# A change to a kernel

A Trainium2 kernel in raw Bass. Each change is traced through the code before it is run; then its result is given, and at the end why.

## The inputs

From the reference program:

~~~python
D_MODEL = 1024
BATCH = 1
SEQ = 512
DEPTH = 1
SSM_HEADS = 16
SSM_HEAD_DIM = 64
SSM_WIDTH = SSM_HEADS * SSM_HEAD_DIM
SSM_GROUPS = 2
SSM_STATE = 128
CONV_WIDTH = 4
CHUNK = 128
CONV_DIM = SSM_WIDTH + 2 * SSM_GROUPS * SSM_STATE
ATT_HEADS = 16
ATT_HEAD_DIM = 64
ATT_WIDTH = ATT_HEADS * ATT_HEAD_DIM
Q_BLOCK = 128
MIX_WIDTH = SSM_WIDTH + ATT_WIDTH
D_FF = 4 * D_MODEL
SPLITS = [SSM_WIDTH,
          SSM_WIDTH + CONV_DIM,
          SSM_WIDTH + CONV_DIM + SSM_HEADS,
          SSM_WIDTH + CONV_DIM + SSM_HEADS + ATT_WIDTH,
          SSM_WIDTH + CONV_DIM + SSM_HEADS + 2 * ATT_WIDTH,
          SSM_WIDTH + CONV_DIM + SSM_HEADS + 3 * ATT_WIDTH]
IN_COLS = SPLITS[-1] + ATT_HEADS
DEEPNORM_ALPHA = (2.0 * DEPTH) ** 0.25
DEEPNORM_BETA = (8.0 * DEPTH) ** -0.25
LN_EPS = 1e-5
RMS_EPS = 1e-5
HEAD_DIM = 64
N_Q_HEADS = 8
N_KV_HEADS = 2
Q_REP = N_Q_HEADS // N_KV_HEADS
ATTN_WIDTH = N_Q_HEADS * HEAD_DIM
KV_WIDTH = N_KV_HEADS * HEAD_DIM
WINDOW = 128
def setup_inputs(seed=0):
    out = dict(first_inputs(seed))
    for name, value in second_inputs(seed + 1).items():
        if name != "x":
            out[name + "_2"] = value
    return out
def setup_inputs(seed=0):
    import zlib
    import numpy as np
    out = dict(_drawn_inputs(seed))
    spreads = {}
    factors = {'conv_b': 6.241,
     'ln1_b': 2.981,
     'ln2_b': 3.117,
     'b_in_2': 3.012,
     'sinks_2': 50.595,
     'ln_v_g_2': 5.92,
     'ln_v_b_2': 25.869,
     'b_spatial_2': 4.199,
     'b_router_2': 3.664,
     'b_gate_2': 8.0,
     'b_up_2': 8.0,
     'b_down_2': 6.376,
     'ln2_b_2': 2.851,
     'b_out_2': 2.905}
    for name, (base, spread) in spreads.items():
        noise = np.random.default_rng([zlib.crc32(name.encode()), seed]).standard_normal(out[name].shape)
        drawn = base * np.exp(spread * noise) if base else spread * noise
        out[name] = __import__('jax').numpy.asarray(drawn.astype(out[name].dtype))
    for name, factor in factors.items():
        out[name] = (out[name] * factor).astype(out[name].dtype)
    return out
~~~

## The kernel

This version passes the check below. Parts that the changes do not touch are left out, as marked.

~~~python
from contextlib import ExitStack
import concourse.bass as bass
from concourse import mybir
F32 = mybir.dt.float32
BF16 = mybir.dt.bfloat16
I32 = mybir.dt.int32
U32 = mybir.dt.uint32
ALU = mybir.AluOpType
ACT = mybir.ActivationFunctionType
AX_X = mybir.AxisListType.X
P = 128
D = 1024
S = 512
T = S // P
KB = D // P
HALF = 512
# ... lines 17 to 30 left out
EXPERTS = 32
# ... lines 32 to 36 left out
CAP = 64
MAX_SLOTS = S * TOP_K // CAP + EXPERTS - 1
LIST = MAX_SLOTS + 1
MOST = S // CAP
SLOT = 4096
RING = 4
# ... lines 43 to 77 left out
class Weights:
# ... lines 79 to 91 left out
    def view(self, key):
# ... lines 93 to 95 left out
        at = (n % RING) * SLOT
# ... lines 97 to 102 left out
    def load(self, sp, keys):
        for key in keys:
# ... lines 105 to 112 left out
            at = (n % RING) * SLOT
# ... lines 114 to 123 left out
    def step(ins):
        count[0] += 1
        ins.then_inc(sem, 1)
        eng.wait_ge(sem, count[0])
    return step
def bc_mid(ap, n):
    return ap.unsqueeze(1).to_broadcast([ap.shape[0], n, ap.shape[-1]])
def bc_last(ap, n):
    return ap.unsqueeze(2).to_broadcast([ap.shape[0], ap.shape[-1], n])
# ... lines 133 to 137 left out
        def sb(name, shape, dt=F32):
            return ctx.enter_context(nc.sbuf_tensor(name, shape, dt))
        sem = G.sem
# ... lines 141 to 152 left out
        ps = G.ps
# ... lines 154 to 283 left out
def stage_streams(nc, A, G):
    with ExitStack() as ctx:
        def sb(name, shape, dt=F32):
            return ctx.enter_context(nc.sbuf_tensor(name, shape, dt))
        sem = G.sem
        ps = G.ps
# ... lines 290 to 300 left out
        rows = sb("sum_rows", [48, S])
# ... lines 302 to 381 left out
        def _(pe):
# ... lines 383 to 410 left out
            def sums():
# ... lines 412 to 415 left out
                for t in range(T):
                    at = slice(t * P, (t + 1) * P)
# ... lines 418 to 523 left out
def stage_mixer(nc, A, G):
# ... lines 525 to 528 left out
    with ExitStack() as ctx:
        def sb(name, shape, dt=F32):
            return ctx.enter_context(nc.sbuf_tensor(name, shape, dt))
        sem = G.sem
        ps = G.ps
# ... lines 534 to 653 left out
        def _(pe):
# ... lines 655 to 708 left out
            def ssm_in(n):
                c, g = n // 2, n % 2
                at = slice(c * P, (c + 1) * P)
# ... lines 712 to 778 left out
        def _(dve):
# ... lines 780 to 829 left out
            def ssm_out(n):
                c, g = n // 2, n % 2
                at = slice(c * P, (c + 1) * P)
# ... lines 833 to 881 left out
        def sem(x):
            return G.sem(f"{name}_{x}")
        self.nc, self.G, self.gain, self.shift = nc, G, gain, shift
        self.u_ok, self.var_ok, self.root_ok = sem("u_ok"), sem("var_ok"), sem("root_ok")
        self.normed, self.step, self.gain_in = sem("normed"), sem("step"), sem("gain_in")
# ... lines 887 to 895 left out
        nc, X = self.nc, self.G.X
# ... lines 897 to 907 left out
        nc, X = self.nc, self.G.X
# ... lines 909 to 913 left out
        nc, X = self.nc, self.G.X
# ... lines 915 to 920 left out
def stage_out(nc, A, G):
    with ExitStack() as ctx:
        def sb(name, shape, dt=F32):
            return ctx.enter_context(nc.sbuf_tensor(name, shape, dt))
        sem = G.sem
        ps = G.ps
# ... lines 927 to 929 left out
        sq_ok, added, ss_done, ss_read, rt_ok, r_ok, scaled = (sem(x) for x in (
            "sq_ok", "sq_added", "ss_done", "ss_read", "rms_root", "rms_ok", "scaled"))
        a_done, y_done, ya_ok, y_read, x_in, turned, h_ok = (sem(x) for x in (
# ... lines 933 to 967 left out
        def _(pe):
            def half(t, banks, k0, done):
# ... lines 970 to 1008 left out
        def _(dve):
# ... lines 1010 to 1028 left out
            gate = G.gate[:, 0, :].rearrange("p (h n) -> p h n", h=2)
# ... lines 1030 to 1094 left out
def stage_ffn(nc, A, G):
    with ExitStack() as ctx:
        def sb(name, shape, dt=F32):
            return ctx.enter_context(nc.sbuf_tensor(name, shape, dt))
        sem = G.sem
        ps = G.ps
# ... lines 1101 to 1135 left out
        def _(sp):
            ln.load(sp)
            G.W.upto(sp, G.W.index[("q2",)] + RING)
            sp.wait_ge(G.y_zeroed, 16 * (-(-(LIST - EXPERTS) * CAP // P)))
# ... lines 1140 to 1143 left out
        def _(act):
# ... lines 1145 to 1148 left out
            for g in range(FG):
                for j in range(2):
                    act.wait_ge(seven.done, seven.product(2 * g, "P1", j))
                    nc.scalar.copy(result("C21", j), bank(2 * g, "P1", j)).then_inc(seven.p1_kept, 1)
                for name in seven.ORDER if g == 0 else ():
                    for j in range(2):
                        act.wait_ge(seven.done, seven.product(1, name, j))
                        nc.scalar.copy(kept(name)[:, j, :], bank(1, name, j)).then_inc(seven.kept_act, 1)
            def copy_x(t):
                act.wait_ge(turned, t + 1)
                for half in range(2 if t < T - 1 else 1):
                    nc.scalar.copy(G.hT[:, 4 * half:4 * half + 4, t * P:(t + 1) * P],
                                   ps[:, 2 * (t % 2) + half, :].rearrange("p (k n) -> p k n", n=P)).then_inc(h_ok, 1)
# ... lines 1162 to 1170 left out
        def _(pe):
            def landed(f):
                for h in range(2):
                    G.W.wait(pe, (("up", "down")[f % 2], f // 2, h))
            def operands_ready(f, name):
                g = f // 2
                if name in ("P1", "P2" if f % 2 else "P3"):
                    G.W.wait(pe, (("up", "down")[f % 2], g, 0 if name == "P1" else 1))
# ... lines 1179 to 1201 left out
            def seven_products(f):
                for name in seven.ORDER:
                    operands_ready(f, name)
                    x, y = x_operand(f, seven.X_OF[name]), y_operand(f, seven.Y_OF[name])
                    for j in range(2):
# ... lines 1207 to 1212 left out
                        else:
                            for b in range(2):
                                at = (2 * j + b) * P
# ... lines 1216 to 1253 left out
        def _(dve):
# ... lines 1255 to 1262 left out
            def up(g):
# ... lines 1264 to 1266 left out
                for h in range(2):
                    G.W.wait(dve, ("up", g, h))
# ... lines 1269 to 1298 left out
            def down(g):
                f = 2 * g + 1
                y = lambda name: y_operand(f, name)
                def keep(*names):
                    for name in names if g else ():
                        for j in range(2):
                            rows = kept(name)[:, j, :]
                            dve.wait_ge(seven.done, seven.product(f, name, j))
                            seven.wait_kept(dve, g - 1, name, j)
                            nc.vector.tensor_tensor(rows, rows, bank(f, name, j), ALU.add).then_inc(seven.kept_dve, 1)
# ... lines 1309 to 1337 left out
            dve.wait_ge(ln.gain_in, 32)
            for t in range(T):
                x, mv = G.X[:, t, :], ln.mv
                for h in range(2):
                    n = 2 * t + h
                    at = slice(h * HALF, (h + 1) * HALF)
                    add(n)
                    dve.wait_ge(dn_read, n + 1)
                    nc.vector.tensor_tensor(out_rows(t, h), out_rows(t, h), G.gate[:, 1, at], ALU.mult).then_inc(gated, 1)
# ... lines 1347 to 1352 left out
                nc.vector.tensor_scalar(mv[:, t, 2:3], mv[:, t, 1:2], EPS, None, ALU.add).then_inc(ln.var_ok, 1)
                nc.vector.scalar_tensor_tensor(out=x, in0=x, scalar=mv[:, t, 0:1], in1=ln.gb[:, 0, :], op0=ALU.subtract,
                                               op1=ALU.mult).then_inc(ln.normed, 1)
                dve.wait_ge(ln.root_ok, t + 1)
# ... lines 1357 to 1361 left out
            nc.vector.tensor_copy(G.hT[:, 4:8, (T - 1) * P:], ps[:, 3, :].rearrange("p (k n) -> p k n", n=P)).then_inc(h_ok, 1)
def stage_second(nc, A, G):
    NB = 2 * T
    with ExitStack() as ctx:
        def sb(name, shape, dt=F32):
            return ctx.enter_context(nc.sbuf_tensor(name, shape, dt))
        sem = G.sem
        ps = G.ps
# ... lines 1370 to 1383 left out
        bsp = sb("b_spatial_cols", [P, 8])
        tb = sb("token_bias", [P, 1152])
# ... lines 1386 to 1391 stand in the diff
        q = {x: sem("s2_" + x) for x in names}
        iota_i = sb("iota_int", [P, P], I32)
        tok_i = sb("token_int", [P, T], I32)
        place_i = sb("rank_of_place_int", [P, EXPERTS], I32)
# ... lines 1396 to 1398 left out
        def _(sp):
            w = [(sinks[:], A["sinks_2"][0:1, :].to_broadcast([P, Q_HEADS])),
# ... lines 1401 to 1403 left out
                 (lnr[:, 0, :], A["ln_v_g_2"][0:1, :].to_broadcast([P, HALF])),
                 (lnr[:, 1, :], A["ln_v_b_2"][0:1, :].to_broadcast([P, HALF])),
                 (b_out[:], A["b_out_2"][0:1, :].to_broadcast([P, D]))]
            for dst, src in w:
                sp.dma_start(dst, src).then_inc(q["params"], 16)
            ln.load(sp)
# ... lines 1410 to 1415 stand in the diff
                             G.X[:, t, :]).then_inc(G.h_out, 16)
        @block.gpsimd
        def _(pool):
            nc.gpsimd.iota(iota_i[:], pattern=[[1, P]], base=0, channel_multiplier=0).then_inc(q["iota_ok"], 1)
            nc.gpsimd.iota(tok_i[:], pattern=[[P, T]], base=0, channel_multiplier=1).then_inc(q["iota_ok"], 1)
            nc.gpsimd.iota(place_i[:, 0:FIXED], pattern=[[1, FIXED]], base=EXPERTS - FIXED, channel_multiplier=0)\
# ... lines 1422 to 1427 left out
            for n in range(NB):
# ... lines 1429 to 1433 left out
                if n == NB - 2:
                    pool.wait_ge(q["gn_mid"], 1)
                    for i, op in ((0, ALU.mult), (1, ALU.add)):
                        nc.gpsimd.tensor_tensor(g[:], g[:], bc_mid(lnr[:, i, :], T), op).then_inc(q["gn_ok"], 1)
                        pool.wait_ge(q["gn_ok"], i + 1)
        @block.scalar
        def _(act):
# ... lines 1441 to 1469 left out
            for b in range(2):
                act.wait_ge(q["sgT_done"], 2 * b + 2)
                nc.scalar.copy(mixT[:, 4 + 2 * b + 1, :], ps[:, 4 + 2 * b + 1, :]).then_inc(q["sgT_ok"], 1)
            def copy_x(t):
                act.wait_ge(q["turned"], t + 1)
                for half in range(2 if t < T - 1 else 1):
                    nc.scalar.copy(G.hT[:, 4 * half:4 * half + 4, t * P:(t + 1) * P],
                                   ps[:, 4 + half, :].rearrange("p (k n) -> p k n", n=P)).then_inc(q["h_ok"], 1)
            ln.root(act, 0)
            ln.root(act, 1)
            copy_x(0)
            ln.root(act, 2)
# ... lines 1482 to 1487 stand in the diff
            G.W.wait(pe, ("q2",))
            w = G.W.view(("q2",))
            for j in range(4):
                for k in range(KB):
                    for a in range(2):
                        m = nc.tensor.matmul(ps[HEAD * a:HEAD * a + HEAD, j, :], w[:, k, 256 * a + HEAD * j:256 * a + HEAD * (j + 1)],
                                             G.hT[:, k, :], start=(k == 0), stop=(k == KB - 1))
# ... lines 1495 to 1561 left out
            def spatial_turned():
# ... lines 1563 to 1565 left out
                nc.tensor.transpose(ps[:, 7, 0:8], bsp_rows[:], G.ident[0:8, 0:8]).then_inc(q["wt_done"], 1)
# ... lines 1567 to 1600 left out
            def out(t):
                if t >= 2:
                    pe.wait_ge(q["y_read"], t - 1)
# ... lines 1604 to 1629 left out
            pe.wait_ge(G.router_in, 32)
            router(0)
            turn_x(1)
# ... lines 1633 to 1638 stand in the diff
        @block.vector
        def _(dve):
            table = chain(dve, q["table_ok"])
            dve.wait_ge(q["iota_ok"], 3 + PERIOD)
            nc.vector.tensor_copy(G.place[:], place_i[0:EXPERTS, :])
            table(nc.vector.tensor_copy(G.iota[:], iota_i[:]))
# ... lines 1645 to 1687 left out
            def spatial_weights():
                dve.wait_ge(q["wt_done"], 1)
                for h in range(2):
                    nc.vector.tensor_tensor(wspT[:, 4 * h:4 * h + 4, :], ps[:, 4 + h, :].rearrange("p (g n) -> p g n", n=P),
                                            bc_mid(G.tri[:], 4), ALU.mult).then_inc(q["wt_ok"], 1)
# ... lines 1693 to 1704 left out
            def gate_scaled():
                dve.wait_ge(q["groot_ok"], 1)
                step(nc.vector.reciprocal(gs[:, 3, :], gs[:, 2, :]))
                nc.vector.tensor_tensor(g3, g3, bc_last(gs[:, 3, :], HEAD), ALU.mult).then_inc(q["gn_mid"], 1)
# ... lines 1709 to 1745 left out
            def finish(t):
# ... lines 1747 to 1749 left out
                nc.vector.tensor_tensor(x2, x2, ps[:, 2 * (t % 2):2 * (t % 2) + 2, :], ALU.add).then_inc(q["y_read"], 1)
                dve.wait_ge(q["y_read"], t + 1)
# ... lines 1752 to 1754 left out
                nc.vector.tensor_scalar(mv[:, t, 2:3], mv[:, t, 1:2], EPS, None, ALU.add).then_inc(ln.var_ok, 1)
                nc.vector.scalar_tensor_tensor(out=x, in0=x, scalar=mv[:, t, 0:1], in1=ln.gb[:, 0, :], op0=ALU.subtract,
                                               op1=ALU.mult).then_inc(ln.normed, 1)
                dve.wait_ge(ln.root_ok, t + 1)
# ... lines 1759 to 1773 left out
            dve.wait_ge(ln.gain_in, 32)
# ... lines 1775 to 1777 left out
            dve.wait_ge(G.router_in, 32)
# ... lines 1779 to 1786 left out
def stage_route(nc, A, G):
    TK = T * TOP_K
    E = EXPERTS
    ctx = G.stage
    def sb(name, shape, dt=F32):
        return ctx.enter_context(nc.sbuf_tensor(name, shape, dt))
    sem = G.sem
    ps = G.ps
    X = G.experts
    top, idx, neg = G.top, G.top_at, G.neg_top
    iota, rank, steps, tok, tok2, upper, place = G.iota, G.rank, G.steps, G.tok, G.tok2, G.upper, G.place
# ... lines 1798 to 1802 left out
    mem = sb("members", [P, T, E])
    cmpn = sb("count_steps", [P, E, MOST - 1])
# ... lines 1805 to 1812 left out
    slothot = sb("slot_token_gate", [P, TK, 2, LIST])
    G.late_tiles = [colhot[:, 4 * n:4 * n + 4, :].rearrange("p a s -> p (a s)") for n in range(4)]
    G.late_tiles += [slothot[:, 4 * n:4 * n + 4].rearrange("p a b s -> p (a b s)") for n in range(4)]
    nrow = sb("slots_row", [P, E])
    key = sb("order_key", [E, E])
# ... lines 1818 to 1824 stand in the diff
    Z = sb("slot_places", [E, LIST])
    upto = sb("upto_row", [P, 2, E])
    sef = sb("slot_expertf", [P, LIST])
    new = sb("slot_new", [P, LIST])
    names = "step exp_ok mem_ok cnt_done hot_ok hot_used list_done".split()
    q = {x: sem("rt_" + x) for x in names}
    share = sb("gate_matrix", [P, T, E])
# ... lines 1832 to 1836 left out
    place_ok, tab_ok, before_ok, Z_ok, hop, list_ok = (sem("rt_" + x) for x in (
        "place_ok", "tab_ok", "before_ok", "slot_places_ok", "hop", "list_ok"))
    G.list_ok, G.list_done = list_ok, q["list_done"]
    G.share_turned = share_turned = sem("rt_share_turned")
# ... lines 1841 to 1852 stand in the diff
        pool.wait_ge(first_ids_ok, 1)
        nc.gpsimd.indirect_dma_start(X.xg[:], None, G.h_dram[:, :], bass.IndirectOffsetOnAxis(X.ids[:, 0:1], 0))\
# ... lines 1855 to 1876 stand in the diff
        m.then_inc(first_listed, 1)
        one = G.ones[0:E, :]
        pe.wait_ge(place_ok, 1)
        nc.tensor.matmul(ps[:, 6, 0:E], one, diag[:], start=True, stop=True).then_inc(hop, 1)
        pe.wait_ge(tab_ok, 1)
# ... lines 1882 to 1903 stand in the diff
        step = chain(dve, q["step"])
        nc.vector.memset(new[:, 0:1], 0.0)
        step(nc.vector.tensor_copy(idxf[:], idx[:, :, 0:TOP_K]))
        step(nc.vector.tensor_tensor(oh[:], bc_mid(iota[:, 0:E], TK), bc_last(idxf[:].rearrange("p t k -> p (t k)"), E),
# ... lines 1908 to 1914 stand in the diff
        step(nc.vector.tensor_tensor(first_at[:], ps[:, 1, 0:T * E].rearrange("p (t e) -> p t e", e=E)[:, :, 0], others[:],
# ... lines 1916 to 1923 stand in the diff
        step(nc.vector.tensor_scalar(nrow[:], nrow[:], 1.0, None, ALU.add))
        eye, numbers, own = G.ident[0:E, 0:E], iota[0:E, 0:E], tok[0:E, 0:1]
# ... lines 1926 to 1939 left out
        nc.vector.tensor_scalar(tab[:, 1, :], M[:], own, None, ALU.mult).then_inc(tab_ok, 1)
# ... lines 1941 to 1944 left out
        dve.wait_ge(hop, 1)
# ... lines 1946 to 1949 left out
        dve.wait_ge(hop, 2)
        nc.vector.tensor_copy(upto[:], ps[:, 7, 0:2 * E].rearrange("p (a e) -> p a e", e=E))
        step(nc.vector.tensor_copy(u_col[:], ps[0:E, 7, 2 * E:2 * E + 1]))
        nc.vector.tensor_scalar(Z[:], iota[0:E, 0:LIST], u_col[:, 0:1], None, ALU.is_ge).then_inc(Z_ok, 1)
# ... lines 1954 to 1962 left out
        dve.wait_ge(hop, 3)
# ... lines 1964 to 1968 left out
        for h in range(2):
            at = slice(8 * h, 8 * h + 8)
# ... lines 1971 to 1979 left out
        nc.vector.scalar_tensor_tensor(out=rowf[:], in0=sl[:], scalar=float(CAP), in1=col[:], op0=ALU.mult, op1=ALU.add)
        step(nc.vector.tensor_scalar(final[:], upto[:, 0, E - 1:E], -2.0, None, ALU.add))
        step(nc.vector.tensor_scalar(kept[:], sl[:], final[:, 0:1], float(2 * LIST * CAP), ALU.is_ge, ALU.mult))
        step(nc.vector.tensor_tensor(rowf[:], rowf[:], kept[:], ALU.add))
        nc.vector.tensor_scalar(G.choice_row[:], rowf[:], float(MAX_SLOTS * CAP), None, ALU.min)
        for m in range(2):
# ... lines 1986 to 1994 stand in the diff
        dve.wait_ge(q["list_done"], 1)
# ... lines 1996 to 2020 stand in the diff
        w = self.A[("w_gate_2", "w_up_2", "w_down_2")[m]][0]
# ... lines 2022 to 2039 stand in the diff
                self.load(sp, m, c, 0)
def stage_experts(nc, A, G):
    X = G.experts
    PARTS = X.PARTS
    ctx = G.stage
    def sb(name, shape, dt=F32):
        return ctx.enter_context(nc.sbuf_tensor(name, shape, dt))
    sem = G.sem
    ps = G.ps
# ... lines 2049 to 2051 left out
    gt, up, sg = (x.rearrange("p (k c) -> p k c", c=CAP) for x in G.late_tiles[3:6])
    hT, xTu = (x.rearrange("p (j n) -> p j n", n=P) for x in G.late_tiles[6:8])
# ... lines 2054 to 2060 stand in the diff
    final_hot = [G.hT[:, m, :] for m in range(2)]
    y_last = gate_tok
    away, final_at = sb("tile_starts", [P, T]), sb("final_token_at", [P, 2, T])
# ... lines 2064 to 2070 stand in the diff
    stats = sb("ln2b_stats", [P, T, 2, 6])
    mv = sb("ln2b_mv", [P, T, 4])
    gain_shift = G.hT[:, 4:8, :].rearrange("p (a k) s -> p a (k s)", a=2)
    moved = [sem(f"ex_gate_moved{c}") for c in range(PARTS)]
    used = [[sem(f"ex_{x}_used{c}") for c in range(PARTS)] for x in ("gate", "up", "down")]
# ... lines 2076 to 2091 left out
    def _(sp):
# ... lines 2093 to 2095 left out
        sp.wait_ge(G.list_ok, 1)
# ... lines 2097 to 2111 left out
        for a, name in enumerate(("ln2_g_2", "ln2_b_2")):
            sp.dma_start(gain_shift[:, a, :], A[name][0:1, :].to_broadcast([P, D])).then_inc(q["gain_in"], 16)
        for t in range(T):
            sp.wait_ge(q["scaled"], t + 1)
            sp.dma_start(A["out"][0, t * P:(t + 1) * P, :], G.X[:, t, :]).then_inc(q["out_done"], 16)
        sp.wait_ge(q["out_done"], 16 * T)
    @block.gpsimd
    def _(pool):
# ... lines 2120 to 2123 left out
        def gather(i):
            at = slice(i, i + 1) if isinstance(i, int) else bass.ds(i, 1)
            nc.gpsimd.tensor_copy(ids[:], G.slot_tokens[:, at]).then_inc(q["ids_ok"], 1)
# ... lines 2127 to 2138 left out
        pool.wait_ge(G.list_ok, 1)
        gather(1)
        last = loop(pool, body)
        before = pool.value_load(G.last_slot[0:1, 1:2], min_val=EXPERTS - 2, max_val=MAX_SLOTS - 2)
# ... lines 2143 to 2145 left out
        pool.wait_ge(G.y_out, before * 32)
        nc.gpsimd.tensor_tensor(tick[:, 2:3], tick[:, 0:1], tick[:, 0:1], ALU.add).then_inc(q["stored"], 1)
        pool.wait_ge(q["stored"], 1)
        for n in range(T * TOP_K):
            if n == KB:
                pool.wait_ge(q["g_done"], last + 1)
                nc.gpsimd.tensor_tensor(tick[:, 2:3], tick[:, 0:1], tick[:, 0:1], ALU.add).then_inc(q["stored"], 1)
                pool.wait_ge(q["stored"], 2)
            nc.gpsimd.indirect_dma_start(plain(n), None, G.y_dram[:, :],
                                         bass.IndirectOffsetOnAxis(G.choice_row[:, n:n + 1], 0)).then_inc(row_in[n], 16)
    @block.scalar
    def _(act):
# ... lines 2158 to 2163 left out
        def x_for_gate(i):
            act.wait_ge(q["x_turned"], i + 1)
            nc.scalar.copy(flat(xTg), ps[:, B_X, :]).then_inc(q["xg_ok"], 1)
        def x_for_up(i):
            nc.scalar.copy(flat(xTu), ps[:, B_X, :]).then_inc(q["xu_ok"], 1)
        def gate_copy(i):
# ... lines 2170 to 2172 left out
            nc.scalar.copy(side_by_side(gate_tok), paired(ps[:, B_G, :])).then_inc(q["g_copied"], 1)
        def up_copy(i):
# ... lines 2175 to 2177 left out
            nc.scalar.copy(side_by_side(up_tok), paired(ps[:, B_U, :])).then_inc(q["u_copied"], 1)
# ... lines 2179 to 2181 left out
        def store(i):
            act.wait_ge(q["y_ok"], i + 1)
            for h in range(2):
                act.dma_start(G.y_dram[bass.ds(i * CAP, CAP), h * HALF:(h + 1) * HALF],
                              y[h * CAP:(h + 1) * CAP, :]).then_inc(G.y_out, 16)
        def move_gate(i):
            at = G.slot_source[0:1, i:i + 1] if isinstance(i, int) else G.slot_source[0:1, bass.ds(i, 1)]
# ... lines 2189 to 2196 left out
        def body(i, first):
# ... lines 2198 to 2200 left out
            if not (isinstance(i, int) and i == 0):
                store(i - 1)
# ... lines 2203 to 2214 stand in the diff
        act.wait_ge(G.list_ok, 1)
        move_gate(1)
# ... lines 2217 to 2225 left out
        nc.scalar.activation(tick[:, 3:4], tick[:, 0:1], ACT.Sqrt).then_inc(q["root_ok"], 1)
        for t in range(T):
            act.wait_ge(q["var_ok"], t + 1)
            nc.scalar.activation(mv[:, t, 2:3], mv[:, t, 2:3], ACT.Sqrt).then_inc(q["root_ok"], 1)
    @block.tensor
    def _(pe):
# ... lines 2232 to 2236 left out
        def turn_x(i, prologue=False):
            pe.wait_ge(G.xg_in, i * 16 + 16)
            if not prologue:
                pe.wait_ge(q["xu_ok"], i)
# ... lines 2241 to 2251 left out
        def product(lhs, bank, m, parts, landed, slot=None):
# ... lines 2253 to 2264 left out
        def down(i, landed, free):
            pe.wait_ge(q["hT_ok"], i + 1)
            if isinstance(i, int) and i == 0:
                pe.wait_ge(q["bias_added"], T)
# ... lines 2269 to 2274 stand in the diff
            pe.wait_ge(q["xg_ok"], i + 1)
            pe.wait_ge(q["g_copied"], i)
            product(xTg, B_G, 0, range(PARTS // 2), now, i)
            if first:
                pe.wait_ge(q["bias_added"], T)
# ... lines 2280 to 2282 left out
            down(i - 1, before, not first)
            turn_gate(i)
            pe.wait_ge(q["xu_ok"], i + 1)
            pe.wait_ge(q["u_copied"], i)
            product(xTu, B_U, 1, range(PARTS), now)
        turn_x(0, True)
# ... lines 2289 to 2306 stand in the diff
        def from_slot(t, rows_from, hot, start, stop):
            for h in range(2):
                rows = slice(h * CAP, (h + 1) * CAP)
                m = nc.tensor.matmul(ps[:, SUMS[t] + h, :], hot[rows, t * P:(t + 1) * P], rows_from[rows, :],
# ... lines 2311 to 2320 left out
        pe.wait_ge(q["bias_added"], T)
        pe.wait_ge(q["y_ok"], last)
# ... lines 2323 to 2328 left out
        pe.wait_ge(q["y_ok"], last + 1)
# ... lines 2330 to 2335 left out
    @block.vector
    def _(dve):
# ... lines 2338 to 2344 stand in the diff
            cols = columns(i, 0)
            dve.wait_ge(q["g_turned"], i + 1)
# ... lines 2347 to 2351 left out
        def hidden(i):
            cols = columns(i, 1)
            dve.wait_ge(q["u_turned"], i + 1)
            nc.vector.tensor_tensor(up, turned_product(B_UT), cols, ALU.add).then_inc(q["u_biased"], 1)
            dve.wait_ge(q["u_biased"], i + 1)
            nc.vector.tensor_scalar(up, up, 7.0, -7.0, ALU.min, ALU.max).then_inc(q["u_clamped"], 1)
# ... lines 2358 to 2361 left out
            nc.vector.scalar_tensor_tensor(out=hT.rearrange("p j (h c) -> p (j h) c", c=CAP), in0=up, scalar=1.0,
                                           in1=gt, op0=ALU.add, op1=ALU.mult).then_inc(q["hT_ok"], 1)
        def result(i, first, to=y):
            dve.wait_ge(q["d_done"], i + 1)
            if not first and to is y:
                dve.wait_ge(G.y_out, i * 32)
# ... lines 2368 to 2374 stand in the diff
                .then_inc(q["bias_added"], 1)
        def body(i, first):
# ... lines 2377 to 2379 left out
            gate(i)
        dve.wait_ge(G.h_out, 16 * T)
# ... lines 2382 to 2391 stand in the diff
        for m in range(2):
            nc.vector.tensor_scalar(final_at[:, m, :], away[:], G.slot_place[:, bass.ds(last - m, 1)], None, ALU.add)\
                .then_inc(at_ok, 1)
        for m in range(2):
            dve.wait_ge(at_ok, m + 1)
            nc.vector.tensor_tensor(final_hot[m].rearrange("p (t n) -> p t n", n=P), bc_mid(G.iota[:], T),
                                    bc_last(final_at[:, m, :], P), ALU.is_equal).then_inc(hot_ok, 1)
        step = chain(dve, q["step"])
# ... lines 2400 to 2404 left out
        dve.wait_ge(q["bias_added"], T)
# ... lines 2406 to 2409 left out
        dve.wait_ge(q["gain_in"], 32)
        for t in range(T):
# ... lines 2412 to 2419 left out
            nc.vector.tensor_scalar(mv[:, t, 2:3], mv[:, t, 1:2], EPS, None, ALU.add).then_inc(q["var_ok"], 1)
            nc.vector.scalar_tensor_tensor(out=x, in0=x, scalar=mv[:, t, 0:1], in1=gain_shift[:, 0, :], op0=ALU.subtract,
                                           op1=ALU.mult).then_inc(q["centred"], 1)
            dve.wait_ge(q["root_ok"], t + 2)
            step(nc.vector.reciprocal(mv[:, t, 3:4], mv[:, t, 2:3]))
            dve.wait_ge(q["centred"], t + 1)
            nc.vector.scalar_tensor_tensor(out=x, in0=x, scalar=mv[:, t, 3:4], in1=gain_shift[:, 1, :], op0=ALU.mult,
                                           op1=ALU.add).then_inc(q["scaled"], 1)
def make_shared(nc, ctx, A):
    def sb(name, shape, dt=F32):
        return ctx.enter_context(nc.sbuf_tensor(name, shape, dt))
    def sem(name):
        return ctx.enter_context(nc.semaphore(name))
    G = Shared()
    G.ps = ctx.enter_context(nc.psum_tensor("banks", [P, 8, HALF], F32))
    G.ident, G.tri, G.strict, G.ones, G.late = (sb(x, [P, P]) for x in ("ident", "tri", "strict", "ones", "late"))
    G.ident_bf, G.causal_bf, G.before_bf = (sb(x, [P, P], BF16) for x in ("ident_bf", "causal_bf", "before_bf"))
    G.pcol = sb("param_cols", [P, P])
    G.mod2 = sb("mod2_cols", [P, 2 * KB])
    G.c_act = sb("c_act", [P, KB])
    G.hT = sb("hT", [P, KB, S])
    G.sums_dram = nc.dram_tensor("running_sums", [32, S], F32)
    G.h_dram = nc.dram_tensor("h_halves", [2 * S, HALF], F32)
    G.y_dram = nc.dram_tensor("expert_rows", [LIST * CAP, D], F32)
# ... lines 2444 to 2450 stand in the diff
        G.stage = ctx
        G.block = ctx.enter_context(nc.Block())
        stage_route(nc, A, G)
        stage_experts(nc, A, G)
def run_stage(nc, A, G, stage, last=False):
    with ExitStack() as ctx:
        made = []
        def sem(name):
            made.append(ctx.enter_context(nc.semaphore(name)))
            return made[-1]
        G.sem = sem
# ... lines 2462 to 2468 left out
def build(nc, A):
    with ExitStack() as ctx:
        G = make_shared(nc, ctx, A)
        def sbc(c, name, shape, dt=F32):
            return c.enter_context(nc.sbuf_tensor(name, shape, dt))
        with ExitStack() as first:
# ... lines 2475 to 2491 left out
                G.X = ctx.enter_context(nc.sbuf_tensor("X", [P, T, D], F32, side="right"))
# ... lines 2493 to 2497 left out
            G.w_router = ctx.enter_context(nc.sbuf_tensor("w_router", [P, KB, EXPERTS], F32, side="right"))
            G.b_router = ctx.enter_context(nc.sbuf_tensor("b_router", [P, EXPERTS], F32, side="right"))
            G.logits = ctx.enter_context(nc.sbuf_tensor("router_logits", [P, T, EXPERTS], F32, side="right"))
            G.top = ctx.enter_context(nc.sbuf_tensor("top8", [P, T, 8], F32, side="right"))
            G.top_at = ctx.enter_context(nc.sbuf_tensor("top8_index", [P, T, 8], U32, side="right"))
            G.iota, G.rank, G.steps, G.tok, G.tok2, G.upper, G.place = (
# ... lines 2504 to 2509 stand in the diff
        G.choice_row = sbc(ctx, "choice_row", [P, T * TOP_K], I32)
        G.slot_tokens = sbc(ctx, "slot_tokens", [P, LIST], I32)
        G.slot_bias = sbc(ctx, "slot_bias_at", [P, LIST], I32)
        G.slot_need = sbc(ctx, "slot_need", [P, LIST], I32)
        G.end_slot = sbc(ctx, "end_slot", [P, EXPERTS], I32)
        G.slot_gates = sbc(ctx, "slot_gates", [P, LIST])
        G.slot_place = sbc(ctx, "slot_token_place", [P, LIST])
        G.order = sbc(ctx, "expert_order", [P, EXPERTS], I32)
        G.slot_source = sbc(ctx, "slot_source", [P, LIST], I32)
        G.last_slot = sbc(ctx, "last_slot", [P, 2], I32)
# ... lines 2520 to 2546 left out
~~~

## The check

Each version is built for the chip and then run in the instruction-level simulator with its race detector on. The run must end, and the outputs must be finite and agree with the reference within bounds. A version can fail by a data race, a semaphore race, a deadlock, NaN or inf, wrong values, a read of memory that it has not written, or a refusal by the build. The simulator fills memory that was never written with NaN and refuses most reads of bytes that still belong to an earlier tile.

## Change 1, to the kernel above

~~~diff
--- before.py
+++ after.py
@@ -1386,6 +1386,8 @@
         lnr = sb("gate_norm_rows", [P, 2, HALF])
         gs = sb("gate_stats", [P, 4, 32])
         b_out = sb("b_out_row", [P, D])
+        bias_rows = sb("expert_bias_rows", [EXPERTS, 2, D])
+        bias_rows_in, bias_turned = sem("expert_bias_rows_in"), sem("expert_bias_turned")
         names = ("params fm_done q_ok k_ok v_ok tm_done tm_read gelu_ok lg_done max_ok neg_ok exp_ok esink_ok sum_ok rinv_ok "
                  "p_ok pt_done pt_read pv_done pv_read wt_done wt_ok gstep gsq_ok groot_ok gn_mid gn_mid2 gn_ok sg_done sg_ok "
                  "sgT_done sgT_ok y_done y_read turned h_ok sm_step out_b pre_ok rl_done rl_read rl_step top_ok iota_ok table_ok").split()
@@ -1410,6 +1412,8 @@
             G.W.upto(sp, len(G.W.plan))
             sp.dma_start(G.w_router[:], A["w_router_2"][0].rearrange("(k p) n -> p k n", p=P)).then_inc(G.router_in, 16)
             sp.dma_start(G.b_router[:], A["b_router_2"][0:1, :].to_broadcast([P, EXPERTS])).then_inc(G.router_in, 16)
+            for m, name in enumerate(("b_gate_2", "b_up_2")):
+                sp.dma_start(bias_rows[:, m, :], A[name][0]).then_inc(bias_rows_in, 16)
             for t in range(T):
                 sp.wait_ge(ln.ready, t + 1)
                 sp.dma_start(G.h_dram[2 * t * P:2 * (t + 1) * P, :].rearrange("(p h) n -> p (h n)", h=2),
@@ -1482,6 +1486,9 @@
             copy_x(1)
             ln.root(act, 3)
             copy_x(2)
+            act.wait_ge(bias_turned, 1)
+            nc.scalar.copy(G.bias_T[:].rearrange("p (e q) -> p q e", q=2 * KB),
+                           ps[:, 0, :].rearrange("p (q e) -> p q e", e=EXPERTS)).then_inc(G.bias_ok, 1)
             copy_x(3)
         @block.tensor
         def _(pe):
@@ -1633,6 +1640,14 @@
             out(3)
             router(1)
             turn_x(2)
+            pe.wait_ge(q["y_read"], 3)
+            pe.wait_ge(bias_rows_in, 32)
+            for m in range(2):
+                for n in range(KB):
+                    rows = paired_rows(bias_rows[:, m, (n % 2) * HALF:(n % 2 + 1) * HALF], n // 2)
+                    x = nc.tensor.matmul(ps[:, 0, (m * KB + n) * EXPERTS:(m * KB + n + 1) * EXPERTS], rows,
+                                         G.ident[0:EXPERTS, 0:EXPERTS], start=True, stop=True)
+            x.then_inc(bias_turned, 1)
             router(2)
             turn_x(3)
             router(3)
@@ -1818,7 +1833,12 @@
     sq = sb("order_square", [E, E])
     n_col, k_col, r_col, p_col, u_col = (sb(x, [E, 1]) for x in (
         "slots_col", "key_col", "rank_col", "place_col", "upto_col"))
-    M = X.place_onehot
+    M = sb("place_onehot", [E, E])
+    cum = G.hT[:, 5, 0:(T + 1) * E].rearrange("p (t e) -> p t e", e=E)
+    cum_ok = sem("rt_members_before_ok")
+    s_col, e_col = sb("slots_start_col", [E, 1]), sb("slots_end_col", [E, 1])
+    own_slots = sb("slot_expert_rows", [E, LIST])
+    own_ok = G.own_ok = sem("rt_slot_experts_ok")
     diag = sb("place_diag", [E, E])
     tab = sb("upto_and_order", [E, 2, E])
     before = sb("slots_before", [E, E])
@@ -1841,12 +1861,12 @@
     share_ok, tables_ok = (sem("rt_" + x) for x in ("share_ok", "gate_matrix_T_ok"))
     G.share_T_ok = tables_ok
     G.bias_sum = sem("rt_bias_sum")
-    bias_turned = G.bias_turned = sem("rt_bias_turned")
     block = G.block
     @block.sync
     def _(sp):
-        sp.dma_start(X.b_down[:], A["b_down_2"][0]).then_inc(X.down_rows_in, 16)
         X.prefetch(sp)
+        for t in range(T):
+            sp.dma_start(X.b_down[t * E:(t + 1) * E, :], A["b_down_2"][0]).then_inc(X.down_rows_in, 16)
     @block.gpsimd
     def _(pool):
         pool.wait_ge(G.h_out, 16 * T)
@@ -1855,22 +1875,15 @@
             .then_inc(G.xg_in, 16)
     @block.scalar
     def _(act):
-        for m, name in enumerate(("b_gate_2", "b_up_2")):
-            act.dma_start(X.b_rows[:, m, :], A[name][0]).then_inc(X.rows_in[m], 16)
         for t in range(T):
             nc.scalar.activation(ex[:, t, :], top[:, t, 0:TOP_K], ACT.Exp, bias=neg[:, t:t + 1],
                                  accum_out=gsum[:, 0, t:t + 1]).then_inc(q["exp_ok"], 1)
     @block.tensor
     def _(pe):
-        pe.wait_ge(q["mem_ok"], 1)
-        for t in range(T):
-            for b in range(t):
-                nc.tensor.matmul(ps[:, 1, t * E:(t + 1) * E], G.ones[:], mem[:, b, :], start=(b == 0), stop=False)
-            m = nc.tensor.matmul(ps[:, 1, t * E:(t + 1) * E], G.strict[:], mem[:, t, :], start=(t == 0), stop=True)
-        m.then_inc(q["cnt_done"], 1)
-        for t in range(T):
-            m = nc.tensor.matmul(ps[:, 2, 0:E], G.ones[:], mem[:, t, :], start=(t == 0), stop=(t == T - 1))
-        m.then_inc(q["cnt_done"], 1)
+        pe.wait_ge(cum_ok, T + 1)
+        nc.tensor.matmul(ps[:, 1, 0:(T + 1) * E], G.ones[:], cum.rearrange("p t e -> p (t e)"), start=True, stop=False)
+        nc.tensor.matmul(ps[:, 1, 0:T * E], G.strict[:], mem[:].rearrange("p t e -> p (t e)"), start=False, stop=True)\
+            .then_inc(q["cnt_done"], 1)
         pe.wait_ge(first_hot_ok, 1)
         for t in range(T):
             m = nc.tensor.matmul(ps[:, 3, 0:1], first_hot[:, t, :], tok2[:, t:t + 1], start=(t == 0), stop=(t == T - 1))
@@ -1882,22 +1895,24 @@
         nc.tensor.matmul(ps[:, 7, 0:2 * E], one, tab[:].rearrange("p a e -> p (a e)"), start=True, stop=True)
         nc.tensor.matmul(ps[0:E, 7, 2 * E:2 * E + 1], tab[:, 0, :], G.ones[0:E, 0:1], start=True, stop=True)\
             .then_inc(hop, 1)
-        X.turn_bias(pe, ps, 0)
         pe.wait_ge(before_ok, 1)
-        nc.tensor.matmul(ps[:, 6, 2 * E:3 * E], one, before[:], start=True, stop=True).then_inc(hop, 1)
+        nc.tensor.matmul(ps[:, 6, 2 * E:3 * E], one, before[:], start=True, stop=True)
+        nc.tensor.matmul(ps[0:E, 6, 3 * E:3 * E + 1], before[:], G.ones[0:E, 0:1], start=True, stop=True).then_inc(hop, 1)
         pe.wait_ge(Z_ok, 1)
         nc.tensor.matmul(ps[:, 7, 4 * E:4 * E + LIST], one, Z[:], start=True, stop=True).then_inc(hop, 1)
-        X.turn_bias(pe, ps, 1).then_inc(bias_turned, 1)
     def list_products(pe):
         pe.wait_ge(share_ok, 1)
         for t in range(T):
-            x = nc.tensor.transpose(ps[0:E, 5, t * P:(t + 1) * P], share[:, t, :], G.ident[:])
+            x = nc.tensor.matmul(ps[t * E:(t + 1) * E, 5, 0:P], share[:, t, :], G.ident[:], start=True, stop=True,
+                                 tile_position=(0, t * E))
         x.then_inc(share_turned, 1)
         for c in range(TK):
             pe.wait_ge(q["hot_ok"], c // 8 + 1)
             x = nc.tensor.matmul(ps[:, 4, 0:2 * LIST], colhot[:, c, :],
                                  slothot[:, c].rearrange("p a s -> p (a s)"), start=(c == 0), stop=(c == TK - 1))
         x.then_inc(q["list_done"], 1)
+        pe.wait_ge(own_ok, 1)
+        nc.tensor.matmul(ps[:, 7, 0:LIST], G.ones[0:E, :], own_slots[:], start=True, stop=True).then_inc(hop, 1)
     G.list_products = list_products
     @block.vector
     def _(dve):
@@ -1908,7 +1923,11 @@
                                      ALU.is_equal))
         nc.vector.tensor_reduce(mem[:], oh[:].rearrange("p (t k) e -> p t e k", k=TOP_K), AX_X, ALU.add)\
             .then_inc(q["mem_ok"], 1)
+        nc.vector.memset(cum[:, 0, :], 0.0).then_inc(cum_ok, 1)
         dve.wait_ge(q["mem_ok"], 1)
+        for t in range(T):
+            dve.wait_ge(cum_ok, t + 1)
+            nc.vector.tensor_tensor(cum[:, t + 1, :], cum[:, t, :], mem[:, t, :], ALU.add).then_inc(cum_ok, 1)
         nc.vector.tensor_scalar(others[:], mem[:, :, 0], -float(2 * S), float(2 * S), ALU.mult, ALU.add).then_inc(others_ok, 1)
         dve.wait_ge(others_ok, 1)
         dve.wait_ge(q["cnt_done"], 1)
@@ -1916,8 +1935,7 @@
                                      ALU.add))
         nc.vector.tensor_tensor(first_hot, bc_mid(rank[:], T), bc_last(first_at[:], P), ALU.is_equal)\
             .then_inc(first_hot_ok, 1)
-        dve.wait_ge(q["cnt_done"], 2)
-        step(nc.vector.tensor_tensor(cmpn[:], bc_last(ps[:, 2, 0:E], MOST - 1), bc_mid(steps[:], E), ALU.is_gt))
+        step(nc.vector.tensor_tensor(cmpn[:], bc_last(ps[:, 1, T * E:(T + 1) * E], MOST - 1), bc_mid(steps[:], E), ALU.is_gt))
         step(nc.vector.tensor_reduce(nrow[:], cmpn[:], AX_X, ALU.add))
         dve.wait_ge(first_listed, 1)
         nc.vector.tensor_scalar(X.ids[:], ps[:, 3, 0:1], upper[:, 0:1], None, ALU.add).then_inc(first_ids_ok, 1)
@@ -1986,9 +2004,13 @@
             nc.vector.tensor_scalar(G.last_slot[:, m:m + 1], upto[:, 0, E - 1:E], -1.0 - m, None, ALU.add)
         nc.vector.tensor_copy(G.end_slot[:], upto[:, 0, :])
         nc.vector.tensor_copy(G.order[:], upto[:, 1, :])
+        step(nc.vector.tensor_copy(s_col[:], ps[0:E, 6, 3 * E:3 * E + 1]))
+        step(nc.vector.tensor_tensor(e_col[:], s_col[:], n_col[:], ALU.add))
+        step(nc.vector.tensor_scalar(own_slots[:], iota[0:E, 0:LIST], s_col[:, 0:1], own, ALU.is_ge, ALU.mult))
+        nc.vector.scalar_tensor_tensor(out=own_slots[:], in0=iota[0:E, 0:LIST], scalar=e_col[:, 0:1], in1=own_slots[:],
+                                       op0=ALU.is_lt, op1=ALU.mult).then_inc(own_ok, 1)
         dve.wait_ge(hop, 4)
         step(nc.vector.tensor_scalar(sef[:], ps[:, 7, 4 * E:4 * E + LIST], float(E - 1), None, ALU.min))
-        nc.vector.tensor_scalar(G.slot_bias[:], sef[:], 2.0 * KB, None, ALU.mult)
         nc.vector.tensor_scalar(G.slot_need[:], sef[:], 16.0, 16.0, ALU.mult, ALU.add)
         step(nc.vector.tensor_tensor(new[:, 1:], sef[:, 1:], sef[:, 0:LIST - 1], ALU.subtract))
         nc.vector.tensor_scalar(G.slot_source[:], new[:], float(3 * KB * D), None, ALU.mult)
@@ -1996,25 +2018,23 @@
         nc.vector.tensor_copy(G.slot_gates[:], ps[:, 4, LIST:2 * LIST])
         nc.vector.tensor_scalar(G.slot_place[:], ps[:, 4, 0:LIST], 0.5, None, ALU.mult).then_inc(place_list_ok, 1)
         nc.vector.tensor_scalar(G.slot_tokens[:], ps[:, 4, 0:LIST], upper[:, 0:1], None, ALU.add).then_inc(list_ok, 1)
+        dve.wait_ge(hop, 5)
+        nc.vector.tensor_scalar(G.slot_bias[:], ps[:, 7, 0:LIST], 2.0 * KB, None, ALU.mult).then_inc(own_ok, 1)
+        dve.wait_ge(own_ok, 2)
 def paired_rows(src, j):
     half = src[:, (j // 2) * 2 * P:(j // 2 + 1) * 2 * P]
     return half.rearrange("p (n k) -> p k n", k=2)[:, j % 2, :]
 class Experts:
     MATS = 3
     PARTS = 4
-    B_BIAS = 2
     def __init__(self, nc, ctx, A, G):
         self.nc, self.A = nc, A
         self.ring = ctx.enter_context(nc.sbuf_tensor("expert_ring", [P, self.MATS + 1, KB, D], F32))
-        self.bias_T = ctx.enter_context(nc.sbuf_tensor("expert_bias_T", [P, EXPERTS * 2 * KB], F32))
-        self.b_down = ctx.enter_context(nc.sbuf_tensor("b_down_rows", [EXPERTS, D], F32))
-        self.place_onehot = ctx.enter_context(nc.sbuf_tensor("place_onehot", [EXPERTS, EXPERTS], F32))
-        self.b_rows = G.hT[0:EXPERTS, 0:4, :].rearrange("p (m k) s -> p m (k s)", m=2)
-        self.rows_in = [ctx.enter_context(nc.semaphore(f"{x}_bias_rows_in")) for x in ("gate", "up")]
+        self.b_down = ctx.enter_context(nc.sbuf_tensor("b_down_rows", [P, D], F32))
         self.xg = ctx.enter_context(nc.sbuf_tensor("slot_x", [P, HALF], F32))
         self.ids = ctx.enter_context(nc.sbuf_tensor("slot_ids", [P, 1], I32))
         self.down_rows_in = ctx.enter_context(nc.semaphore("down_bias_rows_in"))
-        self.share_T = ctx.enter_context(nc.sbuf_tensor("gate_matrix_T", [EXPERTS, S], F32))
+        self.share_T = ctx.enter_context(nc.sbuf_tensor("gate_matrix_T", [P, P], F32))
         self.landed = [[ctx.enter_context(nc.semaphore(f"expert_landed{m}_{c}")) for c in range(self.PARTS)]
                        for m in range(self.MATS)]
     def load(self, sp, m, c, e, place=None):
@@ -2022,18 +2042,10 @@
         k0, nk = c * KB // self.PARTS, KB // self.PARTS
         src = w[bass.ds(e, 1), k0 * P:(k0 + nk) * P, :].rearrange("a (p k) n -> p (a k) n", p=P)
         sp.dma_start(self.ring[:, m if place is None else place, k0:k0 + nk, :], src).then_inc(self.landed[m][c], 16)
-    def bias_product(self, ps, t, b):
-        for h in range(2):
-            x = self.nc.tensor.matmul(ps[:, b + h, :], self.share_T[:, t * P:(t + 1) * P],
-                                      self.b_down[:, h * HALF:(h + 1) * HALF], start=True, stop=True)
-        return x
-    def turn_bias(self, pe, ps, m):
-        pe.wait_ge(self.rows_in[m], 16)
-        for k in range(KB):
-            rows = paired_rows(self.b_rows[:, m, (k % 2) * HALF:(k % 2 + 1) * HALF], k // 2)
-            x = self.nc.tensor.matmul(ps[:, self.B_BIAS, (m * KB + k) * EXPERTS:(m * KB + k + 1) * EXPERTS],
-                                      rows, self.place_onehot[:], start=True, stop=True)
-        return x
+    def bias_product(self, ps, t, h, b):
+        rows = slice(t * EXPERTS, (t + 1) * EXPERTS)
+        return self.nc.tensor.matmul(ps[:, b, :], self.share_T[rows, :], self.b_down[rows, h * HALF:(h + 1) * HALF],
+                                     start=True, stop=True, tile_position=(t * EXPERTS, 0))
     def prefetch(self, sp):
         for m in range(self.MATS):
             for c in range(self.PARTS):
@@ -2054,7 +2066,7 @@
     tick = sb("tick", [1, 4])
     names = ("tick_ok ids_ok x_turned xg_ok xu_ok g_copied u_copied g_turned u_turned g_biased g_clamped sg_ok gated "
              "u_biased u_clamped hT_ok bias_added "
-             "y_ok stored bias_ok gain_in var_ok root_ok centred scaled step out_done").split()
+             "y_ok stored gain_in var_ok root_ok centred scaled step out_done").split()
     q = {x: sem("ex_" + x) for x in names}
     held = sem("ex_held")
     row_in = [sem(f"ex_row_in{c}") for c in range(T * TOP_K)]
@@ -2064,7 +2076,7 @@
     away_ok, at_ok, hot_ok, summed, merged = (sem("ex_" + x) for x in (
         "tile_starts_ok", "final_token_ok", "final_hot_ok", "tile_summed", "tile_merged"))
     SUMS = (4, 2, 6, 0)
-    BIAS_BANKS = (6, 4, 6, 4)
+    BIAS_BANKS = (6, 2, 6, 4)
     BY_DVE = 2
     def plain(n):
         return X.ring[:, X.MATS, n, :] if n < KB else X.ring[:, 0, n - KB, :]
@@ -2203,12 +2215,9 @@
             sigmoid(i)
             up_copy(i)
             x_for_up(i + 1)
-        act.wait_ge(G.bias_turned, 1)
-        nc.scalar.copy(X.bias_T[:].rearrange("p (e q) -> p q e", q=2 * KB),
-                       ps[:, X.B_BIAS, :].rearrange("p (q e) -> p q e", e=EXPERTS)).then_inc(q["bias_ok"], 1)
         x_for_gate(0)
         act.wait_ge(G.share_turned, 1)
-        nc.scalar.copy(X.share_T[:], ps[0:EXPERTS, 5, :]).then_inc(G.share_T_ok, 1)
+        nc.scalar.copy(X.share_T[:], ps[:, 5, 0:P]).then_inc(G.share_T_ok, 1)
         act.wait_ge(G.list_done, 1)
         x_for_up(0)
         gate_copy(0)
@@ -2269,6 +2278,11 @@
             if free:
                 pe.wait_ge(q["y_ok"], i)
             product(hT, B_D, 2, range(PARTS), landed)
+        def bias_sums(half):
+            for h in range(2):
+                for t in (2 * half, 2 * half + 1):
+                    x = X.bias_product(ps, t, h, BIAS_BANKS[t] + h)
+            x.then_inc(G.bias_sum, 1)
         def body(i, first):
             now = need(pe, i)
             before = need(pe, i - 1)
@@ -2289,18 +2303,16 @@
         pe.wait_ge(q["xg_ok"], 1)
         product(xTg, B_G, 0, range(PARTS), 16)
         G.list_products(pe)
-        pe.wait_ge(X.down_rows_in, 16)
+        pe.wait_ge(X.down_rows_in, 16 * T)
         pe.wait_ge(G.share_T_ok, 1)
-        pe.wait_ge(G.list_ok, 1)
-        X.bias_product(ps, 0, BIAS_BANKS[0]).then_inc(G.bias_sum, 1)
+        pe.wait_ge(G.own_ok, 2)
+        pe.wait_ge(q["xu_ok"], 1)
+        bias_sums(0)
         turn_gate(0)
-        pe.wait_ge(q["xu_ok"], 1)
         product(xTu, B_U, 1, range(PARTS), 16)
         pe.wait_ge(q["g_biased"], 1)
-        X.bias_product(ps, 1, BIAS_BANKS[1]).then_inc(G.bias_sum, 1)
-        for t in range(2, T):
-            pe.wait_ge(q["bias_added"], t - 1)
-            X.bias_product(ps, t, BIAS_BANKS[t]).then_inc(G.bias_sum, 1)
+        pe.wait_ge(q["bias_added"], 2)
+        bias_sums(1)
         turn_x(1)
         last = loop(pe, body)
         turn_up(last)
@@ -2338,7 +2350,7 @@
         def columns(i, which):
             src = G.slot_bias[0:1, i:i + 1] if isinstance(i, int) else G.slot_bias[0:1, bass.ds(i, 1)]
             at = dve.value_load(src, min_val=0, max_val=(EXPERTS - 1) * 2 * KB)
-            return X.bias_T[:, bass.ds(at + which * KB, KB)].unsqueeze(2).to_broadcast([P, KB, CAP])
+            return G.bias_T[:, bass.ds(at + which * KB, KB)].unsqueeze(2).to_broadcast([P, KB, CAP])
         def turned_product(bank):
             return ps[:, bank, :].rearrange("p (k c) -> p k c", c=CAP)
         def gate(i):
@@ -2368,7 +2380,7 @@
             at = slice(i, i + 1) if isinstance(i, int) else bass.ds(i, 1)
             nc.vector.tensor_scalar(to, ps[:, B_D, :], G.slot_gates[:, at], None, ALU.mult).then_inc(q["y_ok"], 1)
         def add_bias(t):
-            dve.wait_ge(G.bias_sum, t + 1)
+            dve.wait_ge(G.bias_sum, t // 2 + 1)
             x = G.X[:, t, :].rearrange("p (h n) -> p h n", h=2)
             b = BIAS_BANKS[t]
             nc.vector.scalar_tensor_tensor(out=x, in0=x, scalar=ALPHA, in1=ps[:, b:b + 2, :], op0=ALU.mult, op1=ALU.add)\
@@ -2382,10 +2394,11 @@
         dve.wait_ge(G.list_ok, 1)
         nc.vector.tensor_scalar(away[:], G.iota[:, 0:T], -float(P), None, ALU.mult).then_inc(away_ok, 1)
         add_bias(0)
-        dve.wait_ge(q["bias_ok"], 1)
+        add_bias(1)
+        dve.wait_ge(G.bias_ok, 1)
         gate(0)
-        for t in range(1, T):
-            add_bias(t)
+        add_bias(2)
+        add_bias(3)
         last = loop(dve, body)
         dve.wait_ge(away_ok, 1)
         dve.wait_ge(G.place_list_ok, 1)
@@ -2444,7 +2457,7 @@
     G.h_out, G.y_out, G.y_zeroed = sem("h_out"), sem("y_out"), sem("y_zeroed")
     G.sums_out, G.decays_ok, G.dtf_in = sem("sums_out"), sem("decays_ok"), sem("dtf_in")
     G.gate_bias_in, G.xg_in = sem("gate_bias_in"), sem("xg_in")
-    G.router_in = sem("router_in")
+    G.router_in, G.bias_ok = sem("router_in"), sem("expert_bias_ok")
     return G
 def stage_route_and_experts(nc, A, G):
     with ExitStack() as ctx:
@@ -2504,6 +2517,7 @@
                 ctx.enter_context(nc.sbuf_tensor("route_" + name, shape, F32, side="right"))
                 for name, shape in (("iota", [P, P]), ("rank", [P, P]), ("steps", [P, MOST - 1]), ("tok", [P, T]),
                                     ("tok2", [P, T]), ("upper", [P, 1]), ("place", [EXPERTS, EXPERTS])))
+            G.bias_T = ctx.enter_context(nc.sbuf_tensor("expert_bias_T", [P, EXPERTS * 2 * KB], F32, side="right"))
             G.neg_top = ctx.enter_context(nc.sbuf_tensor("neg_top", [P, T], F32, side="right"))
             run_stage(nc, A, G, stage_second)
         G.gates = sbc(ctx, "choice_gates", [P, T, TOP_K])
~~~

### Trace

1. Hunks in order.
- stage_second: new `bias_rows` [32,2,1024] (8 KiB per partition), sems `bias_rows_in`, `bias_turned`; SP loads two bias matrices.
- ACT copies bank 0 into `G.bias_T`, increments `G.bias_ok`.
- PE turns the biases into bank 0, 16 matmuls against `G.ident[0:32,0:32]`.
- stage_route: `M` local; `cum` aliases `G.hT[:,5,0:160]`; `s_col`, `e_col`, `own_slots`, sems `cum_ok`, `own_ok`.
- SP loads `b_down` four times, 32 partitions each; ACT's bias loads go.
- PE: counts by two matmuls into bank 1; new column `ps[0:E,6,96:97]`; `turn_bias` calls go; share turned by column tiles into bank 5; new matmul into `ps[:,7,0:LIST]`, hop 5.
- DVE: `cum` chain, `cmpn` from bank 1, `own_slots`, `slot_bias` from bank 7.
- Experts: `b_down` [P,D], `share_T` [P,P], `bias_product` by row tile; `BIAS_BANKS` (6,2,6,4); `bias_sums`; waits regrouped.

2. Bank 0 in stage_second. `finish(t)` reads banks `2*(t%2)` onward, so t=0,2 read banks 0-1; `y_read` 3 means finish(2) has read. `out(3)` is already issued and t=3 uses banks 2-3. The 16 matmuls write columns (m*8+n)*32, 0 to 511, each with start and stop; start clears bits, not data, and nothing accumulates. ACT waits `bias_turned`. The bank of `router` is left out. `turn_x(3)` follows; `copy_x` reads banks 4-5 only. The turn needs `y_read` 3 and the DMAs, neither depends on `copy_x(3)`, so no cycle appears.

3. Counts. `cum[0]` is zero, `cum[t+1]=cum[t]+mem[t]`, each waiting `cum_ok` t+1; the last increment makes 5 = T+1, which PE waits. Matmul one writes columns 0-159 with start; matmul two adds strict·mem on 0-127. Columns 128-159 hold totals, read by `cmpn` after `cnt_done` 1, waited earlier on DVE. The group is stopped by a matmul covering 128 of 160 columns. `cum` overwrites `hT[:,5]`, which a later DMA overwrites as `gain_shift` (hT 4:8); the SP waits before it are left out, beyond `list_ok`, which follows `cnt_done` on DVE.

4. `own_slots`. `s_col` is the column sum of `before`, read after `hop` 3, now attached to the second matmul; matmuls complete in program order, as the Trainium skill (TensorE: Matmul & The Clock Gate) states. LIST = 512*4/64+32 = 64. Whether the free index of `before` is expert or place is decided in left-out lines. The two pointer scalars `s_col` and `own` are both fp32. Each step waits, then `own_ok` becomes 1.

5. Bank 7 in route. PE's hop-4 matmul writes `ps[:,7,128:192]`; DVE reads it for `sef` after `hop` 4, and after incrementing `own_ok` to 1. Question: does the hop-5 matmul into `ps[:,7,0:64]` follow that read? It waits `own_ok` 1, which comes before the `sef` read. Its other waits are `share_ok` and `hot_ok`. The loop `for h in range(2): at = slice(8*h, 8*h+8)` stands earlier on DVE than the `own_slots` lines and matches `hot_ok` values 1 and 2; `share_ok` has no increment in the printed lines after `sef`. So after `own_ok` 1, DVE reads bank 7 columns 128-191 while PE is free to write columns 0-63, all quadrants, with no semaphore between. The Trainium skill (PSUM — Partial Sum Buffer) states that two engines on one bank and quadrant collide even at disjoint columns. Line 1995, before `wait_ge(list_done)`, lies in the diff as the `slot_source` line and gives no increment. `list_done` runs from PE to DVE, the wrong direction. The gate product of slot 0 waits `xg_ok`, which stems from `first_ids_ok`, early on DVE. No printed line orders the pair: a bank conflict that is unordered on every schedule, though the bytes are disjoint.

6. Same matmul against other bank-7 users. The `upto` and `u_col` reads precede a `step` and `own_ok`, which closes them. Banks B_X, B_G are left out. The old code put tile 0's bias into banks 6-7 after `list_ok` only, with `xu_ok` waited afterwards, so B_X is not 6 or 7; the new `xu_ok` wait before `bias_sums(0)` indicates B_X is 2 or 3.

7. `own_ok` counts. DVE increments to 1, waits hop 5, increments to 2, waits 2. PE waits 1 in `list_products`, 2 before `bias_sums(0)`. Both increments come from one engine with waits between, so each value has one source. `hop` 5 needs `own_ok` 1, reached before DVE waits `hop` 4; PE issued hop 4 earlier. No cycle. The removed `list_ok` wait on PE is replaced by `own_ok` 2, later on DVE; it covers the `slot_tokens` read of bank 4 only by queue position, and bank 4 is next written as bias in `bias_sums(1)` after `bias_added` 2.

8. Column tiles into bank 5. Tile t writes partitions 32t to 32t+31, columns 0-127, position (0,32t), matching the output's start. Different column tiles may share a bank. ACT copies all 128 partitions after `share_turned`, all written.

9. Row tiles. `bias_sums(0)`: h=0: t=0 bank 6, t=1 bank 2; h=1: t=0 bank 7, t=1 bank 3. Different row tiles use different banks. `bias_sums(1)`: t=2 banks 6,7; t=3 banks 4,5, after `bias_added` 2 and `g_biased` 1. Bank 6 passes from row tile 0 to row tile 2 across that wait. Operands start at partition 32t, equal to the row position. `down_rows_in` reaches 64 only when all four loads land. ACT's bank-5 read precedes through `share_T_ok`.

10. Banks 2-3 under tile 1's bias. `product(xTu, B_U, ...)` and `turn_gate(0)` follow `bias_sums(0)` with no wait on `bias_added`; if B_U or the gate's turn bank were 2 or 3 they would overwrite before `add_bias(1)`. The old code waited `g_biased` before writing 4-5, which places the gate turn there; B_U is left out. `turn_x(1)` follows `bias_added` 2, which closes B_X.

11. DVE order. `add_bias(0)`, `add_bias(1)` wait `bias_sum` 1; `gate(0)` gives `g_biased`; PE then gives `bias_sum` 2 for tiles 2, 3. `G.bias_ok` is made in `make_shared` and reaches 1 in stage_second. `slot_bias` is loaded after `own_ok` 2 on the same engine. Space: `share_T` shrinks from 2 KiB to 512 B; stage_second grows by about 10 KiB against a total that cannot be formed.

12. Weighing. Counts, semaphore values and tile positions close. The one open fault in the printed lines is step 5: the hop-5 matmul writing bank 7 against DVE's `sef` read of bank 7, with `own_ok` raised one instruction too early to cover it. The columns are disjoint, so a detector that goes by bytes would stay silent; one that goes by bank would report it. The expected first failure is a PSUM bank conflict, with a pass as the next likeliest result.

Verdict before the run: it fails with a data race (chance of passing: 42 in 100).

### Result

The version failed with a data race.

~~~text
PsumBankConflict: PSUM bank conflict (core 0): PE WRITE(banks) and the earlier DVE READ(banks) both use PSUM bank 7, partitions 0-31, and nothing orders them: the earlier instruction is DVE instruction #1199 and engine PE is only synchronized with DVE instructions through #1198.
Prior Instruction I-7076 : DVE TensorScalarPtr wait:S[rt_hop]>=4 out=[dt.float32@slot_expertf_set:[[64, 128], [1, 64]]] in=[dt.float32@banks_set+3712:[[4096, 128], [1, 64]], 31] op0=AluOpType.min reverse0=False op1=AluOpType.bypass reverse1=False apply_transpose=False is_tensor_scalar_addr=False is_scalar_tensor_tensor=False is_tensor_tensor_scan=False negate_second_output=False  update:S[rt_step]++1
Current Instruction I-10097 :  PE Matmult wait:S[rt_slot_experts_ok]>=1 out=[dt.float32@banks_set+3584:[[4096, 128], [1, 64]]] in=[dt.float32@slot_expert_rows_set:[[64, 32], [1, 64]], dt.float32@ones_set:[[128, 32], [1, 128]]] start_tensor_calc=True stop_tensor_calc=True tile_size=(32, 128) tile_position=(0, 0)  update:S[rt_hop]++1
~~~

## Trying a fix

Step 5 found this fault. DVE #1199 is the `sef` read (`banks_set+3712`, bank 7 column 128); the PE Matmult at `+3584` is the hop-5 product. Its `rt_slot_experts_ok>=1` covers DVE only through #1198, so `own_ok` must rise after `sef` has been read.

~~~diff
--- before.py
+++ after.py
@@ -2008,8 +2008,8 @@
         step(nc.vector.tensor_tensor(e_col[:], s_col[:], n_col[:], ALU.add))
         step(nc.vector.tensor_scalar(own_slots[:], iota[0:E, 0:LIST], s_col[:, 0:1], own, ALU.is_ge, ALU.mult))
+        dve.wait_ge(hop, 4)
+        step(nc.vector.tensor_scalar(sef[:], ps[:, 7, 4 * E:4 * E + LIST], float(E - 1), None, ALU.min))
         nc.vector.scalar_tensor_tensor(out=own_slots[:], in0=iota[0:E, 0:LIST], scalar=e_col[:, 0:1], in1=own_slots[:],
                                        op0=ALU.is_lt, op1=ALU.mult).then_inc(own_ok, 1)
-        dve.wait_ge(hop, 4)
-        step(nc.vector.tensor_scalar(sef[:], ps[:, 7, 4 * E:4 * E + LIST], float(E - 1), None, ALU.min))
         nc.vector.tensor_scalar(G.slot_need[:], sef[:], 16.0, 16.0, ALU.mult, ALU.add)
         step(nc.vector.tensor_tensor(new[:, 1:], sef[:, 1:], sef[:, 0:LIST - 1], ALU.subtract))
~~~

The `sef` read finishes through `step` before `own_ok` becomes 1, so the hop-5 matmul follows it. `hop` 4 needs only `Z_ok`, raised earlier on DVE, so no cycle arises, and every semaphore count stays the same. No tile is added. The remaining risk is a later conflict that this one hid: tile 1's bias in banks 2 and 3 against `B_U`, whose bank is left out. Chance of passing: 70 in 100.

The patched version passed the check.

The pass confirms that `own_ok` raised after the `sef` read orders the two bank-7 accesses; the patched version was not run on a chip. The patch cures the fault. "`hop` 4 needs only `Z_ok`" leaves out PE's earlier `pe.wait_ge(before_ok, 1)`, harmlessly, since DVE has already waited `hop` 3. A separate semaphore raised after `sef`'s `step`, with a wait by PE in front of the hop-5 matmul, would also order the pair.

## Why change 1 failed

The deciding rule: two engines on one bank and quadrant must be ordered, even at disjoint columns. The Trainium skill (PSUM — Partial Sum Buffer) states it. Before the change the `sef` read was safe because the next printed write to bank 7, tile 0's bias, followed `pe.wait_ge(G.list_ok, 1)`, raised after `sef`'s `step`.

On a chip (not run), an overlap in time would by that page raise `PSUM_COLLISION`, status 1004, and could give `sef` wrong data.

The trace in hindsight. Step 5 decided it. A false phrase in step 6: "after `list_ok` only"; the old code made three waits there: `X.down_rows_in` 16, `G.share_T_ok` 1 and `G.list_ok` 1. Step 5 misnumbers a line: the `slot_source` line is 1994 and line 1995 is `dve.wait_ge(q["list_done"], 1)` itself; that the `slot_source` line gives no increment is true. Step 5 placed `hot_ok` and `share_ok` from left-out lines; the message confirms that nothing past #1198 is ordered. Steps 2, 3, 4, 6, 7 and 10 also rested on left-out lines or guesses. Step 7's claim that bank 4 is next written in `bias_sums(1)` does not fit step 10's guess, which puts the gate's turn, made earlier by `turn_gate(0)`, in banks 4-5. The message settles step 12's doubt: the detector goes by bank. Step 10's `B_U` doubt, which the forecast repeats, concerns lines the patched version keeps; its pass closes that doubt in the simulator only.

To carry over. When an access to a PSUM bank is added, check that it is ordered against every access by another engine to the same bank and quadrant, reads and writes alike. Where it must come after such an access, the semaphore it waits on has to be raised by that access or after it, not by the instruction in front of it; disjoint columns do not separate the two.
